# A change to a kernel

A Trainium2 kernel in raw Bass. Each change is traced through the code before it is run; then its result is given, and at the end why.

## The inputs

From the reference program:

~~~python
D_MODEL = 1024
BATCH = 1
SEQ = 512
DEPTH = 2
DEC_BATCH = 8
DEC_SEQ = 1
PAST_LEN = 4096
PAGE_SIZE = 128
N_AB = (DEPTH + 1) // 2
N_C = DEPTH // 2
EPS = 1e-6
D_A = D_MODEL // 2
CONV_W = 31
H_B = 4
D_BV = D_MODEL // 2
D_BK = D_BV // 2
DK_B = D_BK // H_B
DV_B = D_BV // H_B
GATE_RANK = 16
GATE_TAU = 16.0
GLA_CHUNK = 64
D_IN_AB = 2 * D_A + 2 * D_BK + 2 * D_BV + GATE_RANK
H_C = 16
D_NOPE = 64
D_ROPE = 32
D_V = 64
R_Q = 384
R_KV = 256
D_IN_C = R_Q + R_KV + D_ROPE
ROPE_BASE = 10000.0
MLA_SCALE = (D_NOPE + D_ROPE) ** -0.5
Q_BLOCK = 128
H_P = 8
N_KEYS = 128
N_EXPERTS = N_KEYS * N_KEYS
D_KEY = 256
D_HALF = D_KEY // 2
TOPK = 16
PEER_BLOCK = 128
kernel_name = 'hybrid_conv_gla_mla_peer_step'
~~~

The reference program's inputs, by name, type and shape:

~~~text
x_prompt: float32 [1, 512, 1024]
x_sample: float32 [8, 1, 1024]
cache_ckv: float32 [1, 320, 128, 256]
cache_kpe: float32 [1, 320, 128, 32]
state_conv: float32 [1, 8, 30, 512]
state_gla: float32 [1, 8, 4, 64, 128]
page_table: int32 [8, 32]
ab_norm: float32 [1, 1024]
ab_w_in: float32 [1, 1024, 2576]
conv_w: float32 [1, 31, 512]
conv_b: float32 [1, 512]
conv_ln_g: float32 [1, 512]
conv_ln_b: float32 [1, 512]
gla_w_gate: float32 [1, 16, 256]
gla_b_gate: float32 [1, 256]
gla_head_g: float32 [1, 128]
ab_w_out: float32 [1, 1024, 1024]
c_norm: float32 [1, 1024]
c_w_in: float32 [1, 1024, 672]
c_q_norm: float32 [1, 384]
c_kv_norm: float32 [1, 256]
c_w_q_b: float32 [1, 384, 1536]
c_w_uk: float32 [1, 256, 16, 64]
c_w_uv: float32 [1, 256, 16, 64]
c_w_out: float32 [1, 1024, 1024]
ffn_norm: float32 [2, 1024]
peer_w_q: float32 [2, 1024, 2048]
peer_keys: float32 [2, 8, 2, 128, 128]
peer_u: float32 [2, 16384, 1024]
peer_v: float32 [2, 16384, 1024]
final_norm: float32 [1024]
~~~

## The kernel

This version passes the check below. Parts that the changes do not touch are left out, as marked.

~~~python
from contextlib import ExitStack
import itertools
import numpy as np
import concourse.bass as bass
from concourse import mybir
F32 = mybir.dt.float32
I32 = mybir.dt.int32
U32 = mybir.dt.uint32
ALU = mybir.AluOpType
ACT = mybir.ActivationFunctionType
AX = mybir.AxisListType
D_MODEL, SEQ, DEC_BATCH, PAST_LEN, PAGE = 1024, 512, 8, 4096, 128
# ... lines 13 to 20 left out
H_P, N_KEYS, D_KEY, D_HALF, TOPK = 8, 128, 256, 128, 16
# ... lines 22 to 753 left out
                        nc.tensor.matmul(ps[t][:, 512 * b:512 * b + 512], xT[:, k, cols_of(t)], w_out[:, k, 512 * b:512 * b + 512], start=(k == 4), stop=False)
            def out_conv(t):
                pe.wait_ge(conv_out, 4 if t < 2 else 8)
                for b in range(2):
                    for k in range(4):
                        last = nc.tensor.matmul(ps[t][:, 512 * b:512 * b + 512], xT[:, k, cols_of(t)], w_out[:, k, 512 * b:512 * b + 512], start=False, stop=(k == 3))
                last.then_inc(y_ps, 1)
            def out_sample():
                pe.wait_ge(y_used, 1)
                for k in range(KC):
                    for j in range(4):
                        last = nc.tensor.matmul(ps[0][32 * j:32 * j + 32, 0:256], xT[:, k, SEQ:PADDED], w_out[:, k, 256 * j:256 * j + 256], start=(k == 0), stop=(k == KC - 1))
                last.then_inc(ys_ps, 1)
            pe.wait_ge(qk_in, 32)
            channels(1, K_AT).then_inc(chan_ps, 1)
            pe.wait_ge(chan_act, 1)
            log_gates(0)
            log_gates(1)
            channels(0, K_AT + 128).then_inc(chan_ps, 1)
            pe.wait_ge(chan_act, 2)
            channels(1, Q_AT).then_inc(chan_ps, 1)
            pe.wait_ge(la_in, 1)
            channels(2, Q_AT + 128).then_inc(chan_ps, 1)
            gate(0)
            level(0)
            value(0)
            level(1)
            gate(1)
            level(2)
            value(1)
            level(3)
            rows_half(0, 0)
            level(4)
            rows_half(0, 1)
            level(5)
            rows_half(1, 0)
            level(6)
            rows_half(1, 1)
            level(7)
            rows_half(2, 0)
            rows_half(2, 1)
            turn_keys()
            gate(2)
            value(2)
            gate(3)
            value(3)
            rows_half(3, 0)
            rows_half(3, 1)
            for c in range(NT):
                key_values(c)
            sample_rows()
            outputs(0)
            outputs(1)
            b_transposed(0)
            outputs(2)
            b_transposed(1)
            outputs(3)
            b_transposed(2)
            last_rows()
            b_transposed(3)
            sample_outer(0)
            sample_outer(1)
            out_gla(0)
            sample_read()
            out_gla(1)
            sample_turned()
            mean(0)
            mean(1)
            variance(0)
            variance(1)
            out_gla(2)
            out_conv(0)
            out_conv(1)
            out_gla(3)
            out_conv(2)
            out_sample()
            out_conv(3)
RING = 8
GROUP = 2
GROUPS = TOPK // GROUP
# ... lines 834 to 845 stand in the diff
            return ctx.enter_context(nc.sbuf_tensor(f"p{layer}_{name}", shape, dt))
        def psum(name, shape):
            return ctx.enter_context(nc.psum_tensor(f"p{layer}_{name}", shape, F32))
        sem = signals(nc, ctx, f"p{layer}_")
        rows = sb("rows", [128, RING, 2 * D_MODEL])
        w_q = sb("w_q", [128, H_P, KC, D_KEY])
        keysT = sb("keysT", [128, 2 * H_P * N_KEYS])
        gain = sb("gain", [128, D_MODEL])
        eps = sb("eps", [128, 1])
        iota16 = sb("iota16", [128, TOPK])
        spread = sb("spread", [DEC_BATCH, 128])
        own_row = sb("own_row", [128, DEC_BATCH])
        low_half = sb("low_half", [128, 2])
        quads = sb("quads", [128, 128])
        x_n = sb("x_n", [128, D_MODEL])
        x_rep = sb("x_rep", [128, QUADS, D_MODEL])
        x_smp = sb("x_smp", [128, D_MODEL])
        xT = sb("xT", [128, KC, 128])
        xT_smp = sb("xT_smp", [128, 2, KC, 32])
        rstd = sb("rstd", [128, 1])
        qT = sb("qT", [128, 2, 128])
        qT_smp = sb("qT_smp", [128, 2, 2, 128])
        q_rows = sb("q_rows", [128, D_KEY])
        s = sb("s", [128, 2, N_KEYS])
        s_smp = sb("s_smp", [128, 2, N_KEYS])
        s2 = sb("s2", [128, 2, N_KEYS])
        top = sb("top", [128, 2, TOPK])
        topi = sb("topi", [128, 2, TOPK], U32)
        topf = sb("topf", [128, 2, TOPK])
        cand = sb("cand", [128, TOPK, TOPK])
        cand2 = sb("cand2", [128, TOPK, TOPK])
        best = sb("best", [128, TOPK])
        besti = sb("besti", [128, TOPK], U32)
        split = sb("split", [128, 2, TOPK], U32)
        splitf = sb("splitf", [128, 2, TOPK])
        hit = sb("hit", [128, 2, TOPK, TOPK])
        sel = sb("sel", [128, 2, TOPK])
        rel = sb("rel", [128, TOPK])
        ex = sb("ex", [128, TOPK])
        ex_sum = sb("ex_sum", [128, 1])
        ex_inv = sb("ex_inv", [128, 1])
        pick = sb("pick", [128, 2, TOPK])
        ids = sb("ids", [128, AHEAD + 1, TOPK], U32)
        gates = sb("gates", [128, AHEAD + 1, TOPK])
        smp_pick = sb("smp_pick", [128, 2, TOPK])
        smp_low = sb("smp_low", [128, 2, H_P])
        smp_ids = sb("smp_ids", [128, H_P], U32)
        smp_gates = sb("smp_gates", [128, H_P])
        dots = sb("dots", [128, 4, GROUP])
        acts = sb("acts", [128, 4, GROUP])
        gated = sb("gated", [128, 4, GROUP])
        weights = sb("weights", [128, 4, GROUP, QUAD])
        if out:
            end_gain = gain
            end_rstd = sb("end_rstd", [128, NT + 1])
        acc = psum("acc", [128, QUADS, D_PART])
        acc_smp = psum("acc_smp", [128, 512])
        pick_bank = psum("pick_bank", [128, 512])
        turn = psum("turn", [128, D_MODEL])
        q_bank = psum("q_bank", [128, 512])
        s_bank = psum("s_bank", [128, 512])
        gain_in, small_in, keys_in, zeroed = sem("gain_in"), sem("small_in"), sem("keys_in"), sem("zeroed")
        w_q_in = [sem(f"w_q_in{h}") for h in range(H_P)]
        sq_ready, root_ready, inv_ready, xn_ready, turn_ps, turn_used = (sem(n) for n in ("sq_ready", "root_ready", "inv_ready", "xn_ready", "turn_ps", "turn_used"))
        smp_sq, smp_root, smp_inv, smp_x, smp_xT = (sem(n) for n in ("smp_sq", "smp_root", "smp_inv", "smp_x", "smp_xT"))
        q_ps, q_ready, qT_ps, qT_ready, s_ps, s_ready, smp_s_ps, smp_s = (sem(n) for n in (
            "q_ps", "q_ready", "qT_ps", "qT_ready", "s_ps", "s_ready", "smp_s_ps", "smp_s"))
        rt, looked, routed, rel_ready, ex_ready, ex_inverse, gates_ready, smp_step, pick_ps, picked = (sem(n) for n in (
            "rt", "looked", "routed", "rel_ready", "ex_ready", "ex_inverse", "gates_ready", "smp_step", "pick_ps", "picked"))
        rows_in = [sem(f"rows_in{i}") for i in range(RING)]
        dotted, gelud, gated_ready, weights_ready, rows_used, acc_used, smp_used = (sem(n) for n in (
            "dotted", "gelud", "gated_ready", "weights_ready", "rows_used", "acc_used", "smp_used"))
        end_set, end_in, end_sq, end_root, end_inv, y_ready, y_out = (sem(n) for n in ("end_set", "end_in", "end_sq", "end_root", "end_inv", "y_ready", "y_out"))
        R_STEPS = 18
        block = ctx.enter_context(nc.Block())
        def first_slot(n):
            return TOPK * n + (H_P if n >= SMP_AT else 0)
        SMP_SLOT = TOPK * SMP_AT
        def route_no(m):
            return m + (m >= SMP_ROUTE + AHEAD)
        SMP_ROUTE_NO = SMP_ROUTE + AHEAD
        def query_no(m):
            return m + (m > SMP_FIRST + AHEAD) + (m > SMP_SECOND + AHEAD)
        def smp_query_no(u):
            return (SMP_FIRST, SMP_SECOND)[u] + AHEAD + 1 + u
        def smp_turns(t):
            return 2 * (t > SMP_NORM // H_P)
# ... lines 933 to 936 left out
        SMP_X_TURN = x_turn(SMP_NORM // H_P) + 1 + QUADS
# ... lines 938 to 944 left out
        def _(sp):
            sp.dma_start(gain[:], w["ffn_norm"][layer:layer + 1, :].to_broadcast([128, D_MODEL])).then_inc(gain_in, 16)
            for h in range(H_P):
                sp.dma_start(w_q[:, h], w["w_q_heads"][layer, :, h]).then_inc(w_q_in[h], 16)
# ... lines 949 to 955 left out
            if out:
# ... lines 957 to 959 left out
                last = TOPK * NW + H_P - 1
# ... lines 961 to 967 left out
        def _(pool):
# ... lines 969 to 977 left out
            for n in range(NW):
                if n == SMP_AT:
# ... lines 980 to 986 left out
        def _(act):
            def mean_square(t):
                if t:
                    act.wait_ge(turn_ps, rep_turn(t - 1, QUADS - 1) + 1)
                if t == SMP_NORM // H_P + 1:
# ... lines 992 to 1003 left out
            def smp_mean_square():
                act.wait_ge(xn_ready, SMP_NORM // H_P + 1)
# ... lines 1006 to 1084 left out
            for n in range(NW):
                m = n + AHEAD
                i = first_slot(n) // GROUP
                if n == SMP_AT:
# ... lines 1089 to 1093 left out
                if n == SMP_NORM:
                    smp_mean_square()
                if m < NW:
                    q_out(query_no(m))
                act.wait_ge(picked, n + 1)
                grown = n // H_P + 1 if n % H_P == H_P - 1 and n < NW - 1 else 0
                gelu(i)
                gelu(i + 1)
                if m < NW:
                    qT_out(query_no(m), qT[:])
                if out and n >= NW - 2:
                    end_square(2 * (n - NW + 2))
                gelu(i + 2)
                if m < NW:
# ... lines 1108 to 1111 left out
                if out and n >= NW - 2:
                    end_square(2 * (n - NW + 2) + 1)
                if n == SMP_ROUTE:
                    exps(SMP_ROUTE_NO)
                if n == SMP_NORM:
                    smp_xT_out()
                if n == SMP_NORM + 1:
# ... lines 1119 to 1122 left out
                if n == SMP_FIRST or n == SMP_SECOND:
                    q_out(smp_query_no(n - SMP_FIRST))
                gelu(i + 5)
                if n == SMP_FIRST or n == SMP_SECOND:
                    qT_out(smp_query_no(n - SMP_FIRST), qT_smp[:, n - SMP_FIRST])
                if n in TILE_ENDS:
                    xT_out(n // H_P + 1)
                if out and n == NW - 1:
# ... lines 1131 to 1134 left out
                if m < NW:
# ... lines 1136 to 1139 left out
                if n == SMP_SECOND:
# ... lines 1141 to 1145 left out
        def _(dve):
# ... lines 1147 to 1254 left out
            def sample_slots():
                for g in range(H_P // GROUP):
# ... lines 1257 to 1261 left out
                    if g == 1:
                        add_to_x(SMP_AT // H_P - 1, 1)
# ... lines 1264 to 1274 left out
            for n in range(NW):
                m, t = n + AHEAD, n // H_P
                if n == SMP_AT:
                    sample_slots()
                for g in range(GROUPS):
# ... lines 1280 to 1282 left out
                    dot(slot, x_rep[:, g // 2, :], (2 * g - 12, 2 * g - 11) if out and n == NW - 1 and g >= 6 else ())
                    if g == 0 and n in TILE_ENDS:
                        normalise(t + 1)
                    if g == 0 and n == SMP_NORM:
                        smp_normalise()
                    if g == 1 and n % H_P == 0 and n and n != SMP_AT:
                        add_to_x(t - 1, 1)
                    if g == 2 and 0 < n < NW - 1:
                        spread_picks(n + 1)
                    if g == 5 and n % H_P == H_P - 1:
                        add_to_x(t, 0)
                    if g == 2 and n == SMP_AT:
                        add_sample()
                    if n == SMP_ROUTE:
                        r = SMP_ROUTE_NO
                        if g == 0:
                            dve.wait_ge(smp_s, 1)
                            first8(r, s_smp)
                        if g == 1:
                            next8(r)
                        if g == 2:
                            pairs(r)
                        if g == 3:
                            lookup(r, smp_pick[:, 0, :])
                        if g == 4:
                            softmax(r, smp_pick[:, 1, :])
                            smp_slots()
                    if m < NW:
                        late = n == SMP_ROUTE
                        if g == 3 + late:
                            dve.wait_ge(s_ready, m + 1)
                            first8(route_no(m), s)
                        if g == 4 + late:
                            next8(route_no(m))
                        if g == 5 + late:
                            pairs(route_no(m))
                        if g == 6 + late:
                            lookup(route_no(m), pick[:, 0, :], m)
                if m < NW:
                    softmax(route_no(m), pick[:, 1, :])
            add_to_x(NT - 1, 1)
            if out:
                end_inverse(1, slice(NT, NT + 1))
                end_scale(NT)
        @block.tensor
        def _(pe):
            def transpose_x(t):
                pe.wait_ge(xn_ready, t + 1)
                if t:
                    pe.wait_ge(turn_used, x_turn(t))
                for k in range(KC):
                    last = nc.tensor.transpose(turn[:, 128 * k:128 * k + 128], x_n[:, 128 * k:128 * k + 128], ident[:])
                last.then_inc(turn_ps, 1)
            def spread_x(t, q):
                if t == 0 and q == 0:
                    pe.wait_ge(small_in, 80)
                pe.wait_ge(turn_used, rep_turn(t, q))
                for b in range(2):
                    at = slice(512 * b, 512 * b + 512)
                    last = nc.tensor.matmul(turn[:, at], quads[quad(q), :], x_n[quad(q), at], start=True, stop=True)
                last.then_inc(turn_ps, 1)
            def smp_transpose_x():
                pe.wait_ge(smp_x, 1)
                pe.wait_ge(turn_used, SMP_X_TURN)
                for k in range(KC):
                    last = nc.tensor.transpose(turn[:, 128 * k:128 * k + DEC_BATCH], x_smp[0:DEC_BATCH, 128 * k:128 * k + 128], ident[0:DEC_BATCH, 0:DEC_BATCH])
                last.then_inc(turn_ps, 1)
            def smp_spread_x():
                pe.wait_ge(turn_used, SMP_REP_TURN)
                for b in range(2):
                    last = nc.tensor.matmul(turn[:, 512 * b:512 * b + 512], spread[:], x_smp[0:DEC_BATCH, 512 * b:512 * b + 512], start=True, stop=True)
                last.then_inc(turn_ps, 1)
            def queries(m):
                t, h = divmod(m, H_P)
                pe.wait_ge(turn_used, x_turn(t) + 1)
                pe.wait_ge(w_q_in[h], 16)
                if query_no(m):
                    pe.wait_ge(qT_ready, query_no(m))
                for k in range(KC):
                    last = nc.tensor.matmul(q_bank[:, 0:D_KEY], xT[:, k, :], w_q[:, h, k, :], start=(k == 0), stop=(k == KC - 1))
                last.then_inc(q_ps, 1)
            def smp_queries(u):
                pe.wait_ge(smp_xT, 3)
                pe.wait_ge(turn_used, SMP_X_TURN + 1)
                pe.wait_ge(qT_ready, smp_query_no(u))
                for k in range(KC):
                    for j in range(4):
                        last = nc.tensor.matmul(q_bank[32 * j:32 * j + 32, 0:D_KEY], xT_smp[:, u, k, :], w_q[:, 4 * u + j, k, :], start=(k == 0), stop=(k == KC - 1))
                last.then_inc(q_ps, 1)
            def transpose_q(i):
                pe.wait_ge(q_ready, i + 1)
                for c in range(2):
                    last = nc.tensor.transpose(q_bank[:, 256 + 128 * c:256 + 128 * c + 128], q_rows[:, 128 * c:128 * c + 128], ident[:])
                last.then_inc(qT_ps, 1)
            def scores(m):
                h = m % H_P
                if m == 0:
                    pe.wait_ge(keys_in, 16)
                else:
                    pe.wait_ge(s_ready, m)
                if m == SMP_SECOND + AHEAD + 1:
                    pe.wait_ge(smp_s, 1)
                pe.wait_ge(qT_ready, query_no(m) + 1)
                for c in range(2):
                    at = N_KEYS * (2 * h + c)
                    last = nc.tensor.matmul(s_bank[:, 128 * c:128 * c + 128], qT[:, c, :], keysT[:, at:at + N_KEYS], start=True, stop=True)
                last.then_inc(s_ps, 1)
            def smp_scores():
                pe.wait_ge(s_ready, SMP_SECOND + AHEAD + 1)
                pe.wait_ge(qT_ready, smp_query_no(1) + 1)
                for c in range(2):
                    for u in range(2):
                        for j in range(4):
                            at = N_KEYS * (2 * (4 * u + j) + c)
                            last = nc.tensor.matmul(s_bank[32 * j:32 * j + 32, 128 * c:128 * c + 128], qT_smp[:, u, c, 32 * j:32 * j + 32], keysT[:, at:at + N_KEYS],
                                                    start=(u == 0), stop=(u == 1))
                last.then_inc(smp_s_ps, 1)
            def spread_picks(m):
                pe.wait_ge(routed, route_no(m) + 1)
                pe.wait_ge(gates_ready, route_no(m) + 1)
                if m:
                    pe.wait_ge(picked, m)
                for q in range(QUADS):
                    for e in range(4):
                        last = nc.tensor.matmul(by_quad[quad(e), q], ident[:, quad(q)], pick[:, :, e:TOPK:4], start=True, stop=True)
                last.then_inc(pick_ps, 1)
            def experts(slot, dst, n, first, end):
                for j in range(GROUP):
                    pe.wait_ge(weights_ready, slot + j + 1)
                    for c in range(PARTS):
                        at = D_MODEL + D_PART * c
                        last = nc.tensor.matmul(dst[QUAD * c:QUAD * c + n], weights[:, slot // GROUP % 4, j, 0:n], rows[:, (slot + j) % RING, at:at + D_PART],
                                                start=(first and j == 0), stop=(end and j == GROUP - 1))
                    last.then_inc(rows_used, 1)
            transpose_x(0)
            for m in range(AHEAD):
                queries(m)
                transpose_q(query_no(m))
                scores(m)
                spread_x(0, 2 * m)
                spread_x(0, 2 * m + 1)
            spread_picks(0)
            spread_picks(1)
            for n in range(NW):
                m, t, h = n + AHEAD, n // H_P, n % H_P
                if n == SMP_AT:
                    for g in range(H_P // GROUP):
                        experts(SMP_SLOT + GROUP * g, acc_smp[:, 0:D_PART], DEC_BATCH, g == 0, g == H_P // GROUP - 1)
                if m < NW:
                    queries(m)
                for g in range(GROUPS):
                    q = g // 2
                    if t and h == 0 and g % 4 == 0:
                        pe.wait_ge(acc_used, 2 * (t - 1) + g // 4 + 1)
                    experts(first_slot(n) + GROUP * g, acc[:, q, :], QUAD, h == 0 and g % 4 == 0, h == H_P - 1 and g % 4 == 3)
                    if g == 0 and 0 < n < NW - 1:
                        spread_picks(n + 1)
                    if g == 0 and m < NW:
                        transpose_q(query_no(m))
                    if g == 1 and m < NW:
                        scores(m)
                    if g == 2 and n in TILE_ENDS:
                        transpose_x(t + 1)
                    if g == 2 and n == SMP_NORM:
                        smp_transpose_x()
                    if g == 2 and n == SMP_NORM + 1:
                        smp_spread_x()
                    if g == 2 and n in (SMP_FIRST, SMP_SECOND):
                        smp_queries(n - SMP_FIRST)
                    if g == 4 and n in (SMP_FIRST, SMP_SECOND):
                        transpose_q(smp_query_no(n - SMP_FIRST))
                    if g == 6 and n == SMP_SECOND:
# ... lines 1455 to 2411 left out
    arrays.update((k, a) for k, a in constants().items() if k in _USED)
    arrays.update((k, f()) for k, f in laid_out({n: np.asarray(a) for n, a in inputs.items()}).items() if k in _USED)
# ... lines 2414 to 2419 left out
~~~

## The check

Each version is built for the chip and then run in the instruction-level simulator with its race detector on. The run must end, and the outputs must be finite and agree with the reference within bounds. A version can fail by a data race, a semaphore race, a deadlock, NaN or inf, wrong values, a read of memory that it has not written, or a refusal by the build. The simulator fills memory that was never written with NaN and refuses most reads of bytes that still belong to an earlier tile. The race detector takes semaphore waits and drains, with what follows from them, as order. Queue order serves between TensorE's matmuls and transposes, except in the row-tile case below; on another engine it does not order a compute instruction's write after an earlier compute instruction's read, whatever the distance. It also counts as data races, when nothing orders them, two engines on one PSUM bank and 32-partition quadrant, reads included; two matmuls from different row tiles of one tiling mode into one bank and quadrant; and two Pool instructions in which different Q7 cores both read or both write the same 16 partitions, the cores being counted from each operand's start partition. A wait on an engine's compute instruction covers its earlier compute instructions. Most reads of SBUF or PSUM bytes last written under another tensor's name are refused, padding included.

## Change 1, to the kernel above

~~~diff
--- before.py
+++ after.py
@@ -834,12 +834,12 @@
 NEG = -3.0e38
 NW = NT * H_P
 AHEAD = 2
-SMP_AT = NW - H_P
+SMP_AT = H_P
 QUAD, QUADS, PARTS = 32, 4, 4
 D_PART = D_MODEL // PARTS
 TILE_ENDS = tuple(H_P * t + H_P - AHEAD - 1 for t in range(NT - 1))
 END_ORDER = (0, 1, 2, NT, 3)
-SMP_NORM, SMP_FIRST, SMP_SECOND, SMP_ROUTE = 16, 18, 19, 20
+SMP_NORM, SMP_FIRST, SMP_SECOND, SMP_ROUTE = 0, 2, 3, 4
 def peer_layer(nc, w, layer, ident, x_sb, out=None):
     with ExitStack() as ctx:
         def sb(name, shape, dt=F32):
~~~

### Trace

1. The diff has one hunk, with two lines.
- `SMP_AT` goes from `NW - H_P` to `H_P`. With NT = SEQ/128 = 4, NW = 32, so 24 becomes 8. It touches `first_slot`, `SMP_SLOT`, the `rows` ring, `acc_smp` and `add_to_x`.
- `SMP_NORM, SMP_FIRST, SMP_SECOND, SMP_ROUTE` go from 16, 18, 19, 20 to 0, 2, 3, 4. They touch `route_no`, `query_no`, `smp_turns`, `turn`, `q_bank`, `s_bank` and their semaphores.

2. All five constants drop by 16, two whole tiles. Offsets between them and to `TILE_ENDS` (5, 13, 21) are kept. The sample steps move from tile 2 to tile 0, where the prologue and the `n == 0` special cases can interfere.

3. Slots. `first_slot(7)` = 112 covers 112 to 127, `SMP_SLOT` = 128 covers 128 to 135, and `first_slot(8)` = 136. `first_slot(31)` = 504 ends at 519, which equals `last = TOPK * NW + H_P - 1`. The numbering has no gap, and 128 % RING = 0.

4. Query numbers. `smp_query_no(0)` = 2+2+1 = 5 and `smp_query_no(1)` = 3+2+1+1 = 7. `query_no` gives 4→4, 5→6, 6→8. PE issues `queries(4)` and the first sample query at n=2, `queries(5)` and the second at n=3, then `queries(6)` at n=4: 4, 5, 6, 7, 8, in order. The prologue's m = 0, 1 keep their numbers.

5. Route numbers. `SMP_ROUTE_NO` = 6 and `route_no(6)` = 7. At n=4 DVE routes the sample (6) at g=0 to 4, then m=6 (7) with `late`. `scores(6)` waits `smp_s` since 6 == 3+2+1, and `smp_scores` waits `s_ready` ≥ 6, met after `scores(5)` at n=3. The counts are consistent.

6. Turn counts. `smp_turns(t)` = 2 for t > 0. `SMP_X_TURN = x_turn(0) + 1 + QUADS` = 5 if `x_turn(0)` = 0; the definition is left out. The PE prologue increments `turn_ps` five times: `transpose_x(0)` and four `spread_x(0, ·)`. `smp_transpose_x` at n=0, g=2 is the sixth use and waits `turn_used` ≥ 5. `smp_spread_x` follows at n=1, and `transpose_x(1)` at n=5. Whether the four copies out of `turn` precede loop trip 0 is in left-out lines. DVE's `dot` at n=0 reads `x_rep[:, 0:4]`, so all four are needed in that trip, and none can stand behind `smp_xT_out` at a later trip.

7. Can ACT stall at n=0? `smp_mean_square` waits `xn_ready` ≥ 0//8+1 = 1, the same value `transpose_x(0)` waits for in the prologue, so it is met. DVE's `smp_normalise` at g=0 follows ACT's statistic. PE waits `smp_x` at g=2, and ACT's `smp_xT_out` comes after `gelu(i + 2)`. The `0 < n` exceptions only remove `spread_picks` at n=0, which the prologue already issued for 0 and 1. No cycle shows.

8. `mean_square(t)` has the branch `if t == SMP_NORM // H_P + 1`, now t=1. It follows the sample tile by formula. Its body is left out.

9. `add_to_x` at n=8. The line `n != SMP_AT` skips the usual call, and `sample_slots` calls `add_to_x(SMP_AT // H_P - 1, 1)` = (0, 1) instead. At n=24 the usual (2, 1) now runs. PE at n=8 waits `acc_used` ≥ 1 at g=0 and ≥ 2 at g=4: (0, 0) came at n=7, g=5, and (0, 1) in `sample_slots`. At n=16 it waits 3 and 4, and at n=24 it waits 5 and 6. Each value is reached in sequence.

10. `acc_smp` has its own bank and one group, with `start` at g==0. The Trainium skill, "PSUM — Partial Sum Buffer", says a starting matmul clears the written bits only in its own bank. The `acc` groups are therefore untouched at n=8.

11. Do waits that were implied at n=16 vanish at n=0? `smp_spread_x` reads `spread` without a `small_in` wait, but `spread_x(0, 0)` waited `small_in` ≥ 80 earlier on PE. `smp_queries` reads `w_q` without a `w_q_in` wait. At n=2, u=0 reads heads 0 to 3, and PE has waited heads 0 to 4 through `queries(0..4)`. At n=3, u=1 reads `w_q[:, 4 + j]`, heads 4 to 7. PE has issued only `queries(0..5)`, so `w_q_in[6]` and `w_q_in[7]` are first waited at n=4 and n=5.

12. Is there another order for heads 6 and 7? Each load has its own semaphore. The Trainium skill, "DMA: Bandwidth & Descriptors", warns that completion is not FIFO per issuing engine, and by n=3 PE has waited for no SP DMA issued after head 6's load. The waits `smp_xT`, `turn_used` and `qT_ready` come from engines that show no `w_q_in` wait. At the old n=19 every head had long been waited for.

13. The counts close in steps 3 to 10. The reads of `w_q[:, 6]` and `w_q[:, 7]` in `smp_queries(1)` at n=3 are unordered against their DMA writes on every schedule. If the data had not landed, an unwritten read could be reported, but by n=3 it has probably landed. The forecast is a data race on `w_q`.

Verdict before the run: it fails with a data race (chance of passing: 5 in 100).

### Result

The version failed with a data race.

~~~text
RaceCondition: Single-core race (core 0)
READ(p0_w_q) without proper synchronization with prior op WRITE(p0_w_q) that updates p0_w_q_in6 to 16, but this READ only waited on p0_w_q_in6 >= 0 since its last clear or decrement (32 increments before that are not counted). The prior op is SDMA packets on HWDGE queue of SP (qSPDynamicHW) engines 0,1,2,3,4,5,6,7,8,9,10,11,12,13,14,15 (#41 on engine 0).
Prior Instruction I-1663 :  SP DMACopy out=[dt.float32@p0_w_q_set+12288:[[16384, 128], [1, 2048]]] in=[dt.float32@in_w_q_heads_set+12288:[[16384, 128], [1, 2048]]] queue=qSPDynamicHW mode=Copy oob_is_err=True cce_op=AluOpType.bypass single_packet=False ant_dge_precooked=True  update:S[p0_w_q_in6]+=16
Current Instruction I-11256 :  PE Matmult out=[dt.float32@p0_q_bank_set+32768:[[512, 32], [1, 256]]] in=[dt.float32@p0_w_q_set+12288:[[16384, 128], [1, 256]], dt.float32@p0_xT_smp_set+256:[[512, 128], [1, 32]]] start_tensor_calc=True stop_tensor_calc=False tile_size=(128, 32) tile_position=(0, 64) 
~~~

## Trying a fix

Steps 11 and 12 found it: offset 12288 is 6 * 2048, head 6, read at `tile_position=(0, 64)`, so u=1, j=2, with `p0_w_q_in6` unwaited. Head 7 has the same gap. `smp_queries` must itself wait for the four heads it reads.

~~~diff
--- before.py
+++ after.py
@@ -1366,4 +1366,6 @@
                 pe.wait_ge(turn_used, SMP_X_TURN + 1)
                 pe.wait_ge(qT_ready, smp_query_no(u))
+                for j in range(4):
+                    pe.wait_ge(w_q_in[4 * u + j], 16)
                 for k in range(KC):
                     for j in range(4):
~~~

Each head's load has its own semaphore, raised by 16 once, so the four waits order heads 6 and 7 before their reads, and heads 0 to 5 are only waited for again. The loads are issued at the start of SP's program, so no cycle should arise, and no count changes. The remaining risk is a second fault in left-out lines, such as the branch in `mean_square` or the sample's part of `end_square`, that this race hid. Chance of passing: 83 in 100.

The patched version passed the check.

The run confirms that the four waits remove the reported race and that no other fault was hidden behind it in the check; the patched version was not run on a chip. The patch cures the fault. The waits for heads 0 to 5 repeat ones already passed, so the new order falls on heads 6 and 7 alone. The change stays whole, and no other printed place needs mending.

## Why change 1 failed

The rule comes from the Trainium skill, "DMA: Bandwidth & Descriptors": only a DMA's full semaphore count shows that its data has landed. Before the change, the second sample query came at n=19, after `queries(7)` at n=5 had completed the waits for all heads. On a chip a late load would feed whatever bytes `w_q` held before into the sample queries; whether it is ever that late was not measured.

The trace in hindsight. Steps 11 and 12 decided it and hold. Step 12 rested partly on unprinted ACT and DVE bodies; the message confirms that no wait for head 6's load reached the read. Step 10 counts one group in `acc_smp`, but `experts` opens four, one for each value of `c` on its own 32-partition quadrant; its conclusion about `acc` is unchanged.

Steps 6, 7, 8 and 9 leaned on left-out lines (`x_turn`, the copies out of `turn`, `mean_square`, `add_to_x`). The patched version differs from the failing one only by the added waits, so its pass settles those doubts for the check. Step 13's doubt about an unwritten read is settled: the race was reported.

To carry over. When a change moves work to earlier loop trips, list each DMA-loaded buffer it reads and check that at the new trip a wait for that load's full count still comes before the read, on the reading engine or on an engine whose later signal the reader waits for. Waits supplied by neighbouring code at the old position may now come later.
